# A change to a kernel

A Trainium2 kernel in Tile for eight cores. Each change is traced through the code before it is run; then its result is given, and at the end why.

## The inputs

From the reference program:

~~~python
D_MODEL = 2048
BATCH = 1
SEQ = 128
DEPTH = 2
DEC_BATCH = 1
DEC_SEQ = 512
PAST_LEN = 128
GRID_W = 64
N_DIR = 2
EPS = 1e-6
ROPE_BASE = 10000.0
GLA_HEADS = 6
GLA_DK = 64
GLA_DV = 128
GLA_WIDTH = GLA_HEADS * GLA_DV
GLA_QK_WIDTH = GLA_HEADS * GLA_DK
GLA_LORA = 16
GLA_CHUNK = 64
GLA_GATE_NORM = 16.0
GLA_LOG_DECAY_MIN = -1.0
CM_GROUPS = 4
CM_GROUP_DIM = 128
CM_WIDTH = CM_GROUPS * CM_GROUP_DIM
CM_CHUNK = 128
RW_HEADS = 12
RW_HEAD_DIM = 64
RW_WIDTH = RW_HEADS * RW_HEAD_DIM
RW_DECAY_LORA = 64
RW_ICLR_LORA = 64
RW_GN_EPS = 64e-5
MIX_WIDTH = GLA_WIDTH + CM_WIDTH + RW_WIDTH
SPLIT_SIZES = (GLA_QK_WIDTH, GLA_QK_WIDTH, GLA_WIDTH, GLA_WIDTH, GLA_LORA,
               CM_WIDTH, CM_WIDTH, CM_WIDTH,
               RW_WIDTH, RW_WIDTH, RW_WIDTH, RW_WIDTH, RW_DECAY_LORA, RW_ICLR_LORA)
IN_WIDTH = 7056
kernel_name = 'hybrid_gla_chunkmlp_rwkv7_dit_step'
_first_inputs = setup_float32
_narrow_inputs = setup_float32
~~~

The reference program's inputs, by name, type and shape, before any split over the cores:

~~~text
x_prompt: bfloat16 [1, 128, 2048]
x_sample: bfloat16 [1, 512, 2048]
state_gla: bfloat16 [1, 2, 2, 6, 64, 128]
state_rwkv: bfloat16 [1, 2, 2, 12, 64, 64]
c: bfloat16 [1, 2048]
c_ctx: bfloat16 [2048]
w_mod: bfloat16 [2, 2048, 6144]
b_mod: bfloat16 [2, 6144]
norm_w: bfloat16 [2, 2048]
w_in: bfloat16 [2, 2048, 7056]
w_out: bfloat16 [2, 2048, 2048]
gla_a2: bfloat16 [2, 2, 16, 384]
gla_a_bias: bfloat16 [2, 2, 384]
gla_norm_w: bfloat16 [2, 768]
cm_norm_w: bfloat16 [2, 512]
cm_ws: bfloat16 [2, 4, 128, 128]
cm_bs: bfloat16 [2, 4, 128]
rw_w0: bfloat16 [2, 2, 768]
rw_w2: bfloat16 [2, 2, 64, 768]
rw_a0: bfloat16 [2, 2, 768]
rw_a2: bfloat16 [2, 2, 64, 768]
rw_kk: bfloat16 [2, 768]
rw_ka: bfloat16 [2, 768]
rw_rk: bfloat16 [2, 12, 64]
rw_gn_w: bfloat16 [2, 768]
final_norm_w: bfloat16 [2048]
~~~

## The kernel

This version passes the check below. Parts that the changes do not touch are left out, as marked.

~~~python
import numpy as np
import ml_dtypes
from contextlib import ExitStack
from concourse import mybir
import concourse.bass as bass
ACT = mybir.ActivationFunctionType
ALU = mybir.AluOpType
BF = mybir.dt.bfloat16
F32 = mybir.dt.float32
I32 = mybir.dt.int32
NCORE = 8
T = 640
NT = 5
# ... lines 14 to 18 left out
def _consts():
# ... lines 20 to 24 left out
    c["ident"] = np.eye(128)
    c["tri"] = np.concatenate([
# ... lines 27 to 40 left out
    c["mask"] = np.concatenate(ms, axis=1)
    c["id2"] = (q[:, None] == i[None, :])
    c["ones2"] = np.stack([b == 0, b == 1], axis=1)
    c["ones"] = np.ones((128, 2))
    c["cent"] = np.eye(128) - same / 64.0
    m = np.arange(128)
    mm = m % 64
    rot = np.where(mm % 32 < 16, mm + 16, mm - 16)
    c["eq"] = (p[:, None] == mm[None, :])
    c["rq"] = (p[:, None] == rot[None, :])
    c["ek"] = (p[:, None] == 64 + mm[None, :])
    c["rk_"] = (p[:, None] == 64 + rot[None, :])
    c["bo"] = same
# ... lines 54 to 56 left out
    row, col = t // 64, t % 64
    ang = np.zeros((64, 512))
    for ch in range(64):
        pos = row if ch < 32 else col
        ang[ch] = pos * inv[ch % 16]
    sgn = np.where(np.arange(64) % 32 < 16, -1.0, 1.0)
    cos = np.concatenate([np.ones((64, 128)), np.cos(ang)], axis=1)
# ... lines 64 to 69 stand in the diff
        o += v.shape[1]
    arr = np.concatenate([v.astype(np.float32) for v in c.values()], axis=1)
    return arr.astype(ml_dtypes.bfloat16), off
def kernel(tc, ins, outs):
    with ExitStack() as es:
        _build(es, tc, ins, outs)
def _build(es, tc, ins, outs):
    nc = tc.nc
    es.enter_context(nc.allow_low_precision(reason="bf16 data"))
# ... lines 79 to 90 stand in the diff
    pid = nc.partition_id()
    def tab(vals):
        e = vals[0]
        slope = vals[1] - vals[0]
        if slope:
            e = e + slope * pid
        for j in range(1, 8):
            d = vals[j] - vals[j - 1] - slope
            if d:
                e = e + d * ((pid + (8 - j)) >> 3)
        return nc.s_assert_within(e, min(vals), max(vals), skip_runtime_bounds_check_because="a table over the 8 core indices") if not isinstance(e, int) else e
    def PB():
        return pb.tile([128, 1024], F32, name="pbt")
    def PS(dt=F32):
        return psm.tile([128, 512 if dt == F32 else 1024], dt, name="pst")
    def V(t, lo, n):
        return t[:, lo:lo + n]
    mm = nc.tensor.matmul
    arr, off = _consts()
# ... lines 110 to 116 stand in the diff
    ident = cc_("ident")
# ... lines 118 to 194 stand in the diff
        return tab([a + 64 * c for c in R]), tab(second)
# ... lines 196 to 219 stand in the diff
                src = v[:, :, o:o + n] if isinstance(o, int) else v[:, :, bass.ds(o, n)]
                nc.sync.dma_start(out=t[:, :, lo:lo + n], in_=src)
            d[nm] = t
        return d
    def load_wout(l):
        t = wp.tile([128, 8, 2, 256], BF, name="wout")
        v = ins["w_out"][l]
        cs = bass.ds(256 * pid, 256)
# ... lines 228 to 278 stand in the diff
        for d_ in range(2):
            nc.vector.tensor_scalar(PC[:, 2 + d_:3 + d_], col("rw_a0", 2 * l + d_), 0.5, None, ALU.mult)
        nc.vector.tensor_tensor(PC[:, 4:5], col("rw_gn_w", l), MK[:, 0:1], ALU.mult)
# ... lines 282 to 300 stand in the diff
        for t in range(NT):
            nc.tensor.transpose(p[:, t * 128:(t + 1) * 128], xin[:, t, j * 128:(j + 1) * 128], ident)
        nc.vector.tensor_copy(xT[:, j, :], p[:, 0:T])
    cr = ROW["cond"]
    sc_t = cst.tile([128, 32], F32, name="sc_t")
    nc.scalar.activation(sc_t[:], PR[:, cr:cr + 32], ACT.Tanh, scale=0.5)
# ... lines 307 to 327 stand in the diff
        it = tp.tile([128, 10], I32, name="rs_i")
        y = tp.tile([128, 10], F32, name="rs_y")
        tt = tp.tile([128, 10], F32, name="rs_t")
        nc.vector.tensor_scalar(xs[:, 0:n], ps, scale, eps, ALU.mult, op)
        nc.vector.tensor_scalar(it[:, 0:n], xs[:, 0:n].bitcast(I32), 1, None, ALU.logical_shift_right)
        nc.vector.tensor_scalar(y[:, 0:n].bitcast(I32), it[:, 0:n], -1.0, float(0x5F3759DF), ALU.mult, ALU.add)
        nc.vector.tensor_scalar(xs[:, 0:n], xs[:, 0:n], -0.5, None, ALU.mult)
        for _ in range(3):
            nc.vector.tensor_tensor(tt[:, 0:n], y[:, 0:n], y[:, 0:n], ALU.mult)
            nc.vector.tensor_tensor(tt[:, 0:n], tt[:, 0:n], xs[:, 0:n], ALU.mult)
            nc.vector.scalar_tensor_tensor(y[:, 0:n], tt[:, 0:n], 1.5, y[:, 0:n], ALU.add, ALU.mult)
        return y
    def stats(pieces, nh, rhs_n):
        p = PS()
        for t in range(NT):
            for i, (sq, rhs) in enumerate(pieces):
                mm(p[:, t * nh:(t + 1) * nh], lhsT=sq[:, t * 128:(t + 1) * 128], rhs=rhs,
                   start=i == 0, stop=i == len(pieces) - 1)
        return p[:, 0:NT * nh]
    def bcast(y, nh):
        rep = tp.tile([128, NT, 128], BF, name="rep")
        w = 128 // nh
        nc.vector.tensor_copy(rep[:].rearrange("p t (h w) -> p (t h) w", w=w),
                              y[:, 0:NT * nh].unsqueeze(2).to_broadcast([128, NT * nh, w]))
        p = PB()
        for t in range(NT):
            mm(p[:, t * 128:(t + 1) * 128], lhsT=rep[:, t, :], rhs=ident, start=True, stop=True)
        return p[:, 0:T]
    def gather(dst, src, pat, tag):
        with tc.collective(replica_groups=GR, shared_outs=[dst], sems=1) as cc:
            (recv,) = cc.sems
# ... lines 359 to 368 stand in the diff
        gather(every[:], mine[:], "R p j -> S p R j", tag)
        tot = tp.tile([128, NT], F32, name="sst")
        nc.vector.tensor_reduce(tot[:], every[:].rearrange("p r j -> p j r"), mybir.AxisListType.X, ALU.add)
        y = rsqrt_small(tot[:], NT, 1.0 / 2048.0, 1e-6)
        return bcast(y, 1)
    MT = cst.tile([128, 2, NCH, 128], BF, name="MT")
    nc.gpsimd.memset(MT[:], 0.0)
    ZB = cst.tile([128, 128], BF, name="ZB")
    nc.gpsimd.memset(ZB[:], 0.0)
    TW = cst.tile([128, T], BF, name="TW")
    nc.gpsimd.memset(TW[64:65, :], 1.0)
    LO = cst.tile([128, T], BF, name="LO")
    nc.gpsimd.memset(LO[0:32, :], 1.0)
    lnq = cst.tile([128, 1], F32, name="lnq")
    nc.gpsimd.memset(lnq[:], float(np.log(0.125)))
    def make_h(l, M):
        hT = big.tile([128, 8, 2, T], BF, name="xch")
# ... lines 386 to 392 stand in the diff
                                        ALU.mult, ALU.add)
        gather(hT[:], h[:], "R p j f -> S p R j f", f"h{l}")
        return hT
    def proj_(hT, w, n=128):
        p = PB()
        for kt in range(16):
            for a, b in ((0, 512), (512, T)):
                mm(p[0:n, a:b], lhsT=w[:, kt, 0:n], rhs=hT[:, kt // 2, kt % 2, a:b], start=kt == 0, stop=kt == 15)
        return p[0:n, 0:T]
    def sb(name, shape=(128, T), dt=BF):
        n = int(np.prod(shape[1:]))
        if n == T:
            if dt == F32:
                t = rf.tile([128, T], F32, name="rf")
            else:
                t = ro.tile([128, T], BF, name="ro")
            if len(shape) == 2:
                return t[:]
            if len(shape) == 3:
                return t[:].rearrange("p (a b) -> p a b", a=shape[1])
            return t[:].rearrange("p (a b c) -> p a b c", a=shape[1], b=shape[2])
        return st.tile(list(shape), dt, name=name)
    ps_ = [slice(0, 64), slice(64, 128)]
    tri = [cc_("tri", 256 * d, 256) for d in range(2)]
    def silu_gate(p, name):
        tg = sb(name + "t", dt=BF)
        g = sb(name + "g")
        nc.scalar.activation(tg[:], p, ACT.Tanh, scale=0.5)
        nc.scalar.activation(g[:], p, ACT.Copy, scale=0.5)
# ... lines 422 to 432 stand in the diff
        nc.vector.tensor_copy(AL[64:128, :], p[64:128, :])
        p = proj(W["K"])
        k = sb("k")
        nc.any.tensor_copy(k[:], p)
        sqk = sb("sqk")
        nc.scalar.activation(sqk[:], p, ACT.Square, scale=col("rw_kk", l))
        kk = sb("kk")
        nc.vector.tensor_scalar(kk[:], k[:], col("rw_kk", l), None, ALU.mult)
        y = rsqrt_small(stats([(sqk, cc_("ones2"))], 2, 2), 10, 1.0, 1e-24, ALU.max)
        kkn = sb("kkn")
        nc.vector.tensor_tensor(kkn[:], kk[:], bcast(y, 2), ALU.mult)
        p = proj(W["R"])
        r = sb("r")
        nc.any.tensor_copy(r[:], p)
        p = proj(W["V"])
# ... lines 448 to 450 left out
        p = PS(BF)
        for t in range(NT):
            nc.tensor.transpose(p[:, t * 128:(t + 1) * 128], v[:, t * 128:(t + 1) * 128], ident)
        nc.any.tensor_copy(VT[:].rearrange("p t n -> p (t n)"), p[:, 0:T])
        AR, BT, KT, EE, KD = [], [], [], [], []
        for d in range(2):
            p = PB()
            for t in range(NT):
                mm(p[:, t * 128:(t + 1) * 128], lhsT=TW[0:65, t * 128:(t + 1) * 128], rhs=S["W2"][0:65, d, :],
# ... lines 460 to 463 left out
            nc.vector.tensor_scalar(lw[:].rearrange("p t n -> p (t n)"), tw[:], -0.5 * C0, -0.5 * C0, ALU.mult, ALU.add)
            p = PB()
            for a, b in ((0, 512), (512, T)):
                mm(p[:, a:b], lhsT=S["A2"][64:128, d, :], rhs=AL[64:128, a:b], start=True, stop=True)
            ti = sb(f"ti")
            nc.scalar.activation(ti[:], p[:, 0:T], ACT.Tanh, scale=0.5, bias=PC[:, 2 + d:3 + d])
            icn = sb(f"icn")
            nc.vector.tensor_scalar(icn[:], ti[:], -0.5, -0.5, ALU.mult, ALU.add)
            kf = sb(f"kf")
            nc.vector.tensor_scalar(kf[:], ti[:], PC[:, 0:1], PC[:, 1:2], ALU.mult, ALU.add)
# ... lines 474 to 478 left out
            for t in range(NT):
                mm(pi[:, t * 128:(t + 1) * 128], lhsT=lw[:, t, :], rhs=tri[d][:, 0:128], start=True, stop=True)
# ... lines 481 to 487 left out
            for t in range(NT):
                mm(pe[:, t * 128:(t + 1) * 128], lhsT=lw[:, t, :], rhs=tri[d][:, 128:256], start=True, stop=True)
# ... lines 490 to 495 left out
            kt_ = sb(f"kt{d}")
            nc.vector.tensor_tensor(kt_[:], kd[:], eN[:], ALU.mult)
            AR.append(ar); BT.append(bt); KT.append(kt_); EE.append(ee); KD.append(kd)
        ks = sb("ks")
        nc.vector.tensor_tensor(ks[:], KD[0][:], KD[1][:], ALU.add)
        rks = sb("rks")
        nc.vector.tensor_tensor(rks[:], r[:], ks[:], ALU.mult)
        p = PB()
        for a, b in ((0, 512), (512, T)):
            mm(p[:, a:b], lhsT=S["RKB"][:], rhs=rks[:, a:b], start=True, stop=True)
        bon = sb("bon")
        nc.vector.tensor_tensor(bon[:], v[:], p[:, 0:T], ALU.mult)
        MA, X, RH, TOK = [], [], [], []
# ... lines 509 to 515 stand in the diff
                p = PS(BF)
                nc.tensor.transpose(p[:, 0:128], AR[d][:, 0, ts], ident)
                nc.tensor.transpose(p[:, 128:256], BT[d][:, ts], ident)
                nc.tensor.transpose(p[:, 256:384], KT[d][:, ts], ident)
                nc.any.tensor_copy(rhs_t[:, d, :, 0:64], p[:, 0:128].rearrange("p (h n) -> p h n", h=2))
                nc.any.tensor_copy(tok[:, d].rearrange("p a n -> p (a n)"), p[:, 128:384])
                for h in range(2):
                    hs = ps_[h]
                    p = PS()
                    for q in range(2):
                        c0 = t * 128 + q * 64
                        cs = slice(c0, c0 + 64)
                        po = p[ps_[q], :]
                        mm(po[:, 0:128].rearrange("p (a n) -> p a n", a=2), lhsT=BT[d][hs, cs], rhs=AR[d][hs, :, cs],
                           start=True, stop=True)
                        mm(po[:, 128:256].rearrange("p (a n) -> p a n", a=2), lhsT=KT[d][hs, cs], rhs=AR[d][hs, :, cs],
                           start=True, stop=True)
                        mm(po[:, 256:320], lhsT=AR[d][hs, 0, cs], rhs=BT[d][hs, cs], start=True, stop=True)
                    nc.vector.tensor_tensor(ma[:, d, h, :], p[:, 0:320], cc_("mask", 320 * d, 320), ALU.mult)
            p = PS()
            for d in range(2):
                for h in range(2):
                    u = d * 2 + h
                    for q in range(2):
                        mm(p[ps_[q], u * 64:(u + 1) * 64], lhsT=ma[ps_[q], d, h, 128:192],
                           rhs=VT[ps_[q], t, h * 64:(h + 1) * 64], start=True, stop=True)
            nc.any.tensor_copy(rhs_t[:].rearrange("p d h n -> p (d h) n")[:, :, 64:128],
                               p[:, 0:256].rearrange("p (u n) -> p u n", u=4))
# ... lines 544 to 550 stand in the diff
                pv = p[:, 0:512].rearrange("p (u a n) -> p u a n", u=4, a=2)
                for u in range(4):
                    for q in range(2):
# ... lines 554 to 560 stand in the diff
                    nc.any.tensor_copy(Qn[:, :, 0, :], pv[:, :, 0, :])
                Q = [[Qn[ps_[q], u, 0, :] for u in range(4)] for q in range(2)]
                QT = [[Qn[ps_[q], u, 1, :] for u in range(4)] for q in range(2)]
                p = PS()
                for u in range(4):
                    for q in range(2):
# ... lines 567 to 573 stand in the diff
            for u in range(4):
                for q in range(2):
                    mm(p[ps_[q], u * 128:(u + 1) * 128], lhsT=TT[ps_[q], u, :], rhs=rv[ps_[q], u, :], start=True, stop=True)
            x = sb(f"x{t}", (128, 4, 128))
            nc.any.tensor_copy(x[:].rearrange("p u n -> p (u n)"), p[:, 0:512])
            for q in range(2):
                c = 2 * t + q
                cs = slice(c * 64, c * 64 + 64)
                p = PS()
                pv = p[:, 0:256].rearrange("p (d a n) -> p d a n", d=2, a=2)
                for d in range(2):
                    mm(pv[:, d, 0, :], lhsT=ident, rhs=AR[d][:, 1, cs], start=True, stop=False)
# ... lines 586 to 588 left out
                    for h in range(2):
                        u = 2 * d + h
                        mm(pv[ps_[h], d, 1, :], lhsT=ident[ps_[q], ps_[q]], rhs=ident[ps_[q], ps_[q]], start=True, stop=False)
                        mm(pv[ps_[h], d, 1, :], lhsT=x[ps_[q], u, 0:64], rhs=tok[ps_[q], d, 0, h * 64:(h + 1) * 64],
                           start=False, stop=True)
                nc.any.tensor_copy(rh[:, :, cs], pv[:, :, 0, :])
                for h in range(2):
                    nc.any.tensor_copy(MT[ps_[h], :, c, h * 64:(h + 1) * 64], pv[ps_[h], :, 1, :])
            MA.append(ma); X.append(x); TOK.append(tok)
        SS = sb("SS", (128, 2, NCH, 128))
        SF = sb("SF", (128, 2, 128))
        for d in range(2):
            for first, n in ((0, 2), (2, 8)):
# ... lines 602 to 606 left out
                else:
                    nc.gpsimd.tensor_copy(SS[:, d, order[0], :], S["SIT"][:, d, :])
        def sstep(d, c, dst):
            t, q = c // 2, c % 2
            p = PS()
# ... lines 612 to 628 left out
        SM = tp.tile([128, 256], BF, name="SM")
        p = PS(BF)
        for d in range(2):
            nc.tensor.transpose(p[:, d * 128:(d + 1) * 128], SF[:, d, :], ident)
# ... lines 633 to 636 left out
        for q in range(2):
            p = PS()
            for t in range(NT):
                c = 2 * t + q
                cs = slice(c * 64, c * 64 + 64)
                po = p[:, t * 64:(t + 1) * 64]
                for d in range(2):
                    mm(po, lhsT=SS[:, d, c, :], rhs=rh[:, d, cs], start=d == 0, stop=False)
# ... lines 645 to 653 left out
        for a, b in ((0, 512), (512, T)):
            mm(p[:, a:b], lhsT=cc_("cent"), rhs=yb[:, a:b], start=True, stop=True)
# ... lines 656 to 658 left out
        nc.scalar.activation(ysq[:], p[:, 0:T], ACT.Square)
        y = rsqrt_small(stats([(ysq, cc_("ones2"))], 2, 2), 10, 1.0 / 64.0, 64e-5)
        yn = sb("yn")
        nc.vector.scalar_tensor_tensor(yn[:], yc[:], PC[:, 4:5], bcast(y, 2), ALU.mult, ALU.mult)
        nc.vector.tensor_tensor(yn[:], yn[:], bon[:], ALU.add)
        def cm(vT, sqs, u, wst, bs, nw, rows, vcols, out):
            vt = sb("cmvt", (128, NT, 128))
            p = PS(BF)
            for t in range(NT):
                nc.tensor.transpose(p[:, t * 128:(t + 1) * 128], vT[:, t * 128:(t + 1) * 128], ident)
            y = rsqrt_small(stats(sqs, 1, 1), NT, 1.0 / 128.0, 1e-6)
            nc.vector.tensor_tensor(vt[:], p[:, 0:T].rearrange("p (t n) -> p t n", n=128),
                                    y[:, 0:NT].unsqueeze(2).to_broadcast([128, NT, 128]), ALU.mult)
# ... lines 672 to 674 left out
            nc.vector.scalar_tensor_tensor(out[rows, :].rearrange("p (t n) -> p t n", n=128),
                                           p[rows, 0:T].rearrange("p (t n) -> p t n", n=128), nw[rows, :],
                                           bs[rows, :].unsqueeze(1).to_broadcast([bs[rows, :].shape[0], NT, 128]),
                                           ALU.mult, ALU.add)
            nc.vector.tensor_tensor(out[rows, :], out[rows, :], u[rows, :], ALU.mult)
        hi = slice(64, 128)
        sq1, sq2 = sb("cms1"), sb("cms2")
        nc.gpsimd.tensor_tensor(sq1[hi, :], k[hi, :], k[hi, :], ALU.mult)
        nc.gpsimd.tensor_tensor(sq2[hi, :], v[hi, :], v[hi, :], ALU.mult)
        cmo = sb("cmo")
        cm(k, [(sq1[hi, :], cc_("ones", 0, 1)[hi, :]), (sq2[hi, :], cc_("ones", 0, 1)[hi, :])], r, S["WST"][:, 1, :],
# ... lines 686 to 692 stand in the diff
        qk = sb("qk")
        nc.any.tensor_copy(qk[:], p)
        p = proj(W["GV"])
        gv = sb("gv")
        nc.any.tensor_copy(gv[:], p)
        VG = sb("VG", (128, NT, 128))
        p = PS(BF)
        for t in range(NT):
            nc.tensor.transpose(p[:, t * 128:(t + 1) * 128], gv[:, t * 128:(t + 1) * 128], ident)
        nc.any.tensor_copy(VG[:].rearrange("p t n -> p (t n)"), p[:, 0:T])
        p = PB()
        for t in range(NT):
            mm(p[:, t * 128:(t + 1) * 128], lhsT=LO[0:17, t * 128:(t + 1) * 128],
               rhs=S["GA2"][0:17].rearrange("p d n -> p (d n)"), start=True, stop=True)
# ... lines 707 to 713 left out
        for t in range(NT):
            for d in range(2):
                mm(p[ps_[d], t * 128:(t + 1) * 128], lhsT=la[:, t, d * 64:(d + 1) * 64], rhs=tri[d][:, 0:128],
# ... lines 717 to 725 left out
        for e_, r_, ex, nm in (("eq", "rq", eb, "qt"), ("ek", "rk_", enb, "ktg")):
            p1, p2 = PB(), PB()
            for a, b in ((0, 512), (512, T)):
                mm(p1[:, a:b], lhsT=cc_(e_), rhs=qk[:, a:b], start=True, stop=True)
                mm(p2[:, a:b], lhsT=cc_(r_), rhs=qk[:, a:b], start=True, stop=True)
            t1, t2, o = sb("rt1"), sb("rt2"), sb(nm)
            nc.vector.tensor_tensor(t1[:], p1[:, 0:T], cc_("cos"), ALU.mult)
            nc.vector.tensor_tensor(t2[:], p2[:, 0:T], cc_("sin"), ALU.mult)
            nc.vector.tensor_tensor(t1[:], t1[:], t2[:], ALU.add)
            nc.vector.tensor_tensor(o[:], t1[:], ex[:], ALU.mult)
            qkt.append(o)
        qt, kg = qkt
        AGm = sb("AGm", (128, 2, NT, 64))
        for d in range(2):
            p = PS()
            for t in range(NT):
                for q in range(2):
                    cs = slice(t * 128 + q * 64, t * 128 + q * 64 + 64)
                    mm(p[ps_[q], t * 64:(t + 1) * 64], lhsT=kg[ps_[d], cs], rhs=qt[ps_[d], cs], start=True, stop=True)
            nc.vector.tensor_tensor(AGm[:, d], p[:, 0:320].rearrange("p (t n) -> p t n", n=64),
                                    cc_("mask", 320 * d + 64, 64).unsqueeze(1).to_broadcast([128, NT, 64]), ALU.mult)
        KTT = sb("KTT", (128, NT, 128))
        p = PS(BF)
        for t in range(NT):
            nc.tensor.transpose(p[:, t * 128:(t + 1) * 128], kg[:, t * 128:(t + 1) * 128], ident)
        nc.any.tensor_copy(KTT[:].rearrange("p t n -> p (t n)"), p[:, 0:T])
        NG = sb("NG", (128, NCH, 128))
        for q in range(2):
            for t in range(NT):
                c = 2 * t + q
                p = PS()
# ... lines 757 to 759 left out
        for d in range(2):
            for first, n in ((0, 2), (2, 8)):
# ... lines 762 to 766 left out
                else:
                    nc.gpsimd.tensor_copy(SG[ps_[d], order[0], :], S["SGI"][ps_[d], :])
                for i, c in enumerate(order):
# ... lines 770 to 775 left out
                    nc.vector.scalar_tensor_tensor(dst, SG[ps_[d], c, :], eg[ps_[d], c:c + 1], NG[ps_[d], c, :],
                                                   ALU.mult, ALU.add)
        og = sb("og")
        osq = sb("osq")
        for q in range(2):
            p = PS()
            for t in range(NT):
                c = 2 * t + q
                cs = slice(c * 64, c * 64 + 64)
                po = p[:, t * 64:(t + 1) * 64]
                mm(po, lhsT=SG[:, c, :], rhs=qt[:, cs], start=True, stop=False)
# ... lines 787 to 790 left out
            nc.scalar.activation(osq[:].rearrange("p (t q n) -> p t q n", q=2, n=64)[:, :, q, :], pv, ACT.Square)
        y = rsqrt_small(stats([(osq, cc_("ones", 0, 1))], 1, 1), NT, 1.0 / 128.0, 1e-6)
        on = sb("on")
        nc.vector.scalar_tensor_tensor(on[:], og[:], PC[:, 6:7], bcast(y, 1), ALU.mult, ALU.mult)
        sqv = sb("cms1")
        nc.gpsimd.tensor_tensor(sqv[:], qk[:], qk[:], ALU.mult)
        cmg = sb("cmo")
# ... lines 798 to 806 stand in the diff
            p = PB()
            for kt in range(16):
                for a, b in ((0, 512), (512, T)):
                    mm(p[:, a:b], lhsT=wout[:, kt // 2, kt % 2, j * 128:(j + 1) * 128], rhs=OT[:, kt // 2, kt % 2, a:b],
                       start=kt == 0, stop=kt == 15)
            for cd, a, b in SEGS:
                nc.vector.scalar_tensor_tensor(xT[:, j, a:b], p[:, a:b], M[:, 4 + j, cd:cd + 1], xT[:, j, a:b],
# ... lines 814 to 833 stand in the diff
        nc.vector.scalar_tensor_tensor(yT[:, j, :], xT[:, j, :], col("final", j), bc, ALU.mult, ALU.mult)
    yt = t1p.tile([128, NT, 256], BF, name="xin")
    for j in range(2):
        p = PS(BF)
        for t in range(NT):
            nc.tensor.transpose(p[:, t * 128:(t + 1) * 128], yT[:, j, t * 128:(t + 1) * 128], ident)
        nc.any.tensor_copy(yt[:, :, j * 128:(j + 1) * 128], p[:, 0:T].rearrange("p (t n) -> p t n", n=128))
    YA = big.tile([128, 8, NT, 256], BF, name="xch")
    gather(YA[:], yt[:], "R p t n -> S p R t n", "y")
    nc.sync.dma_start(out=outs[0][0].rearrange("p (s n) -> p s n", s=8), in_=YA[:, :, 0, :])
    for t in range(4):
        nc.sync.dma_start(out=outs[1][0, t * 128:(t + 1) * 128, :].rearrange("p (s n) -> p s n", s=8), in_=YA[:, :, t + 1, :])
~~~

## The check

Each version is built for the chip and then run in the instruction-level simulator with its race detector on. The run must end, and the outputs must be finite and agree with the reference within bounds. A version can fail by a data race, a semaphore race, a deadlock, NaN or inf, wrong values, a read of memory that it has not written, or a refusal by the build. The simulator fills memory that was never written with NaN and refuses most reads of bytes that still belong to an earlier tile. Tile gives a tile its slot at its first write; tiles of one tag take their slots in the order in which the code first writes them, while other ready work may be reordered; a deadlock over slots is found when the kernel is built. The race detector takes semaphore waits and drains, with what follows from them, as order. Queue order serves between TensorE's matmuls and transposes, except in the row-tile case below; on another engine it does not order a compute instruction's write after an earlier compute instruction's read, whatever the distance. It also counts as data races, when nothing orders them, two engines on one PSUM bank and 32-partition quadrant, reads included; two matmuls from different row tiles of one tiling mode into one bank and quadrant; and two Pool instructions in which different Q7 cores both read or both write the same 16 partitions, the cores being counted from each operand's start partition. A wait on an engine's compute instruction covers its earlier compute instructions. Most reads of SBUF or PSUM bytes last written under another tensor's name are refused, padding included.

## Change 1, to the kernel above

~~~diff
--- before.py
+++ after.py
@@ -64,6 +64,7 @@
     sin = np.concatenate([np.zeros((64, 128)), np.sin(ang) * sgn[:, None]], axis=1)
     c["cos"] = np.concatenate([cos, cos], axis=0)
     c["sin"] = np.concatenate([sin, sin], axis=0)
+    c = {k: c[k] for k in ("ident", "ones", "ones2", "tri", "bo", "cent", "id2", "mask", "eq", "rq", "ek", "rk_", "cos", "sin")}
     off, o = {}, 0
     for k, v in c.items():
         off[k] = (o, v.shape[1])
@@ -79,12 +80,14 @@
     GR = [list(range(NCORE))]
     cst = es.enter_context(tc.sbuf_pool(name="cst", bufs=1))
     wp = es.enter_context(tc.sbuf_pool(name="wp", bufs=1))
+    wp2 = es.enter_context(tc.sbuf_pool(name="wp2", bufs=2))
     wm_p = es.enter_context(tc.sbuf_pool(name="wm", bufs=2))
     big = es.enter_context(tc.sbuf_pool(name="bigs", bufs=1))
     st = es.enter_context(tc.sbuf_pool(name="st", bufs=1))
-    ro = es.enter_context(tc.sbuf_pool(name="ro", bufs=28))
+    ro = es.enter_context(tc.sbuf_pool(name="ro", bufs=26))
     rf = es.enter_context(tc.sbuf_pool(name="rf", bufs=2))
     tp = es.enter_context(tc.sbuf_pool(name="tp", bufs=2))
+    qp = es.enter_context(tc.sbuf_pool(name="qp", bufs=4))
     t1p = es.enter_context(tc.sbuf_pool(name="t1p", bufs=1))
     pb = es.enter_context(tc.psum_pool(name="pb", bufs=2))
     psm = es.enter_context(tc.psum_pool(name="psm", bufs=4))
@@ -110,7 +113,8 @@
     cdram = nc.inline_tensor(arr)
     CW = arr.shape[1]
     C = cst.tile([128, CW], BF, name="C")
-    nc.scalar.dma_start(out=C[:], in_=cdram[:, :])
+    CE = off["tri"][0]
+    nc.sync.dma_start(out=C[:, 0:CE], in_=cdram[:, 0:CE])
     def cc_(k, lo=0, n=None):
         o, w = off[k]
         return C[:, o + lo:o + (w if n is None else lo + n)]
@@ -118,77 +122,83 @@
     mk = np.zeros((8, 128, 4), np.float32)
     for c in range(8):
         mk[c, :64, 0] = 1.0
-        mk[c, 64:, 0] = 1.0 if c < 4 else 0.0
-        mk[c, 64:, 1] = 0.0 if c < 4 else 1.0
+        mk[c, 64:, 0] = 1.0 if c >= 4 else 0.0
+        mk[c, 64:, 1] = 0.0 if c >= 4 else 1.0
         mk[c, :, 2] = 1.0 if c < 6 else 0.0
         mk[c, :, 3] = 0.0 if c < 6 else 1.0
     mkd = nc.inline_tensor(mk)
     MK = cst.tile([128, 4], F32, name="MK")
-    nc.scalar.dma_start(out=MK[:], in_=mkd[bass.ds(pid, 1), :, :].rearrange("a p c -> (a p) c"))
+    nc.sync.dma_start(out=MK[:], in_=mkd[bass.ds(pid, 1), :, :].rearrange("a p c -> (a p) c"))
     R = list(range(8))
     own64 = [64 * c for c in R]
-    sec64 = [512 + 64 * (c & 3) for c in R]
+    sec64 = [256 + 64 * c for c in R]
     glaH = [min(c, 5) for c in R]
     cmG = [128 * max(c - 6, 0) for c in R]
-    cmR = [64 * c for c in R]
+    cmR = [64 * (c ^ 4) for c in R]
     prm = cst.tile([128, 128], BF, name="prm")
     nc.vector.memset(prm[:], 0.0)
     ROW = {}
     rr = [0]
-    def addrow(name, n):
+    def addrow(name, n, at=None):
+        if at is not None:
+            rr[0] = at
         ROW[name] = rr[0]
         rr[0] += n
         return ROW[name]
-    for nm in ("rw_a0",):
-        r0 = addrow(nm, 4)
-        v = ins[nm].rearrange("l d n -> (l d) n")
-        nc.scalar.dma_start(out=prm[r0:r0 + 4, 0:64], in_=v[:, bass.ds(tab(own64), 64)])
-        nc.scalar.dma_start(out=prm[r0:r0 + 4, 64:128], in_=v[:, bass.ds(tab(sec64), 64)])
+    def load_wmod(l, parts, r_=None):
+        v = ins["w_mod"][l].rearrange("(kt p) n -> p kt n", p=128)
+        r_ = r_ or {}
+        for s in parts:
+            t = wm_p.tile([128, 16, 256], BF, name="wmod")
+            nc.sync.dma_start(out=t[:], in_=v[:, :, bass.ds(256 * pid + 2048 * s, 256)])
+            r_[s] = t
+        return r_
+    def two(v):
+        return v.rearrange("r (a n) -> r a n", n=64)
+    def pair_rows(v, r0, n):
+        w = v.rearrange("r (g n) -> r g n", n=64)
+        nc.sync.dma_start(out=prm[r0:r0 + n, :].rearrange("r (a n) -> r a n", a=2), in_=w[:, bass.ds(pid, 2, step=4), :])
+    r0 = addrow("cond", 32)
+    nc.sync.dma_start(out=prm[r0:r0 + 16, :], in_=ins["c_ctx"][:].rearrange("(k n) -> k n", k=16))
+    nc.sync.dma_start(out=prm[r0 + 16:r0 + 32, :], in_=ins["c"].rearrange("b (k n) -> (b k) n", k=16))
+    r0 = addrow("b_mod", 12)
+    for l in range(2):
+        nc.sync.dma_start(out=prm[r0 + 6 * l:r0 + 6 * l + 6, :],
+                          in_=ins["b_mod"][l].rearrange("(s g j n) -> s g j n", s=3, j=2, n=128)[:, bass.ds(pid, 1)]
+                          .rearrange("s g j n -> s (g j) n"))
+    r0 = addrow("norm_w", 4)
+    nc.sync.dma_start(out=prm[r0:r0 + 4, :], in_=ins["norm_w"].rearrange("l (g j n) -> l g j n", j=2, n=128)[:, bass.ds(pid, 1)]
+                      .rearrange("l g j n -> l (g j) n"))
+    xin = t1p.tile([128, NT, 256], BF, name="xin")
+    cs256 = bass.ds(256 * pid, 256)
+    nc.sync.dma_start(out=xin[:, 0, :], in_=ins["x_prompt"][0, :, cs256])
+    nc.sync.dma_start(out=xin[:, 1:5, :], in_=ins["x_sample"][0, :, cs256].rearrange("(t p) n -> p t n", p=128))
+    wmod0 = load_wmod(0, (0, 1))
+    r0 = addrow("rw_a0", 4, 64)
+    pair_rows(ins["rw_a0"].rearrange("l d n -> (l d) n"), r0, 4)
     for nm in ("rw_kk", "rw_ka", "rw_gn_w"):
         r0 = addrow(nm, 2)
-        v = ins[nm]
-        nc.scalar.dma_start(out=prm[r0:r0 + 2, 0:64], in_=v[:, bass.ds(tab(own64), 64)])
-        nc.scalar.dma_start(out=prm[r0:r0 + 2, 64:128], in_=v[:, bass.ds(tab(sec64), 64)])
+        pair_rows(ins[nm], r0, 2)
     r0 = addrow("rw_rk", 2)
-    v = ins["rw_rk"].rearrange("l h n -> l (h n)")
-    nc.scalar.dma_start(out=prm[r0:r0 + 2, 0:64], in_=v[:, bass.ds(tab(own64), 64)])
-    nc.scalar.dma_start(out=prm[r0:r0 + 2, 64:128], in_=v[:, bass.ds(tab(sec64), 64)])
+    pair_rows(ins["rw_rk"].rearrange("l h n -> l (h n)"), r0, 2)
     r0 = addrow("gla_norm", 2)
-    nc.scalar.dma_start(out=prm[r0:r0 + 2, :], in_=ins["gla_norm_w"][:, bass.ds(tab([128 * h for h in glaH]), 128)])
+    nc.sync.dma_start(out=prm[r0:r0 + 2, :], in_=ins["gla_norm_w"][:, bass.ds(tab([128 * h for h in glaH]), 128)])
     r0 = addrow("cmG", 2)
-    nc.scalar.dma_start(out=prm[r0:r0 + 2, :], in_=ins["cm_norm_w"][:, bass.ds(tab(cmG), 128)])
+    nc.sync.dma_start(out=prm[r0:r0 + 2, :], in_=ins["cm_norm_w"][:, bass.ds(tab(cmG), 128)])
     r0 = addrow("cmR", 2)
-    nc.scalar.dma_start(out=prm[r0:r0 + 2, 64:128], in_=ins["cm_norm_w"][:, bass.ds(tab(cmR), 64)])
-    r0 = addrow("norm_w", 4)
-    for l in range(2):
-        nc.scalar.dma_start(out=prm[r0 + 2 * l:r0 + 2 * l + 2, :],
-                            in_=ins["norm_w"][l, bass.ds(256 * pid, 256)].rearrange("(j n) -> j n", j=2))
-    r0 = addrow("b_mod", 12)
-    for l in range(2):
-        for s in range(3):
-            nc.scalar.dma_start(out=prm[r0 + 6 * l + 2 * s:r0 + 6 * l + 2 * s + 2, :],
-                                in_=ins["b_mod"][l, bass.ds(256 * pid + 2048 * s, 256)].rearrange("(j n) -> j n", j=2))
+    nc.sync.dma_start(out=prm[r0:r0 + 2, 64:128], in_=ins["cm_norm_w"][:, bass.ds(tab(cmR), 64)])
     r0 = addrow("final", 2)
-    nc.scalar.dma_start(out=prm[r0:r0 + 2, :],
-                        in_=ins["final_norm_w"][bass.ds(256 * pid, 256)].rearrange("(j n) -> j n", j=2))
-    r0 = addrow("cond", 32)
-    nc.scalar.dma_start(out=prm[r0:r0 + 16, :], in_=ins["c_ctx"][:].rearrange("(k n) -> k n", k=16))
-    nc.scalar.dma_start(out=prm[r0 + 16:r0 + 32, :], in_=ins["c"].rearrange("b (k n) -> (b k) n", k=16))
-    pp_ = PS(BF)
-    nc.tensor.transpose(pp_[:, 0:128], prm[:], ident)
+    nc.sync.dma_start(out=prm[r0:r0 + 2, :],
+                      in_=ins["final_norm_w"][bass.ds(256 * pid, 256)].rearrange("(j n) -> j n", j=2))
     PR = cst.tile([128, 128], F32, name="PR")
-    nc.vector.tensor_copy(PR[:], pp_[:, 0:128])
+    NE = ROW["rw_a0"]
+    for lo, hi_ in ((0, 64), (64, 128)):
+        pp_ = PS(BF)
+        nc.tensor.transpose(pp_[:, 0:64], prm[lo:hi_, :], ident[lo:hi_, lo:hi_])
+        nc.vector.tensor_copy(PR[:, lo:hi_], pp_[:, 0:64])
     def col(name, i=0):
         r = ROW[name] + i
         return PR[:, r:r + 1]
-    def load_wmod(l):
-        v = ins["w_mod"][l].rearrange("(kt p) n -> p kt n", p=128)
-        r_ = []
-        for s in range(3):
-            t = wm_p.tile([128, 16, 256], BF, name="wmod")
-            nc.sync.dma_start(out=t[:], in_=v[:, :, bass.ds(256 * pid + 2048 * s, 256)])
-            r_.append(t)
-        return r_
     t4 = [0, 0, 0, 0, 1, 1, 1, 1]
     oG = [0 if c < 6 else c - 5 for c in R]
     def offs(a, second):
@@ -196,24 +206,24 @@
     WSPEC = {
         "WA": [(0, 128, lambda: 6928)],
         "K": [(0, 64, lambda: tab([4624 + o for o in own64])),
-              (64, 64, lambda: tab([4624 + sec64[c] if c < 4 else 2832 + 64 * c for c in R]))],
+              (64, 64, lambda: tab([4624 + sec64[c] if c >= 4 else 3088 + 64 * c for c in R]))],
         "R": [(0, 64, lambda: tab([3856 + o for o in own64])),
-              (64, 64, lambda: tab([3856 + sec64[c] if c < 4 else 2320 + 64 * c for c in R]))],
+              (64, 64, lambda: tab([3856 + sec64[c] if c >= 4 else 2576 + 64 * c for c in R]))],
         "V": [(0, 64, lambda: tab([5392 + o for o in own64])),
-              (64, 64, lambda: tab([5392 + sec64[c] if c < 4 else 2832 + 64 * (c ^ 1) for c in R]))],
+              (64, 64, lambda: tab([5392 + sec64[c] if c >= 4 else 3088 + 64 * (c ^ 1) for c in R]))],
         "LO": [(0, 16, lambda: 2304)],
         "QK": [(0, 64, lambda: tab([64 * c if c < 6 else 2832 + 128 * (c - 6) for c in R])),
                (64, 64, lambda: tab([384 + 64 * c if c < 6 else 2896 + 128 * (c - 6) for c in R]))],
         "GV": [(0, 128, lambda: tab([768 + 128 * c if c < 6 else 2320 + 128 * (c - 6) for c in R]))],
         "GG": [(0, 128, lambda: tab([1536 + 128 * c if c < 6 else 3344 + 128 * (c - 6) for c in R]))],
         "RG": [(0, 64, lambda: tab([6160 + o for o in own64])),
-               (64, 64, lambda: tab([6160 + sec64[c] if c < 4 else 3344 + 64 * c for c in R]))],
+               (64, 64, lambda: tab([6160 + sec64[c] if c >= 4 else 3600 + 64 * c for c in R]))],
     }
     WORD = ["WA", "K", "R", "V", "LO", "QK", "GV", "RG", "GG"]
-    def load_win(l):
+    def load_win(l, names, d=None):
         v = ins["w_in"][l].rearrange("(kt p) n -> p kt n", p=128)
-        d = {}
-        for nm in WORD:
+        d = {} if d is None else d
+        for nm in names:
             t = wp.tile([128, 16, 16 if nm == "LO" else 128], BF, name="w" + nm)
             for lo, n, f in WSPEC[nm]:
                 o = f()
@@ -228,51 +238,54 @@
         nc.sync.dma_start(out=t[:, 0:6, 1, :], in_=v[0:768, cs].rearrange("(s p) n -> p s n", p=128))
         nc.sync.dma_start(out=t[:, 6:8, 1, :], in_=v[768:1024, cs].rearrange("(s p) n -> p s n", p=128))
         nc.sync.dma_start(out=t[0:64, :, 0, :], in_=v[1280:1792, cs].rearrange("(s p) n -> p s n", p=64))
-        nc.sync.dma_start(out=t[64:128, 0:4, 0, :], in_=v[1792:2048, cs].rearrange("(s p) n -> p s n", p=64))
-        nc.sync.dma_start(out=t[64:128, 4:8, 0, :], in_=v[1024:1280, cs].rearrange("(s p) n -> p s n", p=64))
+        nc.sync.dma_start(out=t[64:128, 0:4, 0, :], in_=v[1024:1280, cs].rearrange("(s p) n -> p s n", p=64))
+        nc.sync.dma_start(out=t[64:128, 4:8, 0, :], in_=v[1792:2048, cs].rearrange("(s p) n -> p s n", p=64))
         return t
     def load_small(l):
         d = {}
-        W2 = wp.tile([128, 2, 128], BF, name="W2")
-        A2 = wp.tile([128, 2, 128], BF, name="A2")
-        for lo, tb in ((0, own64), (64, sec64)):
-            o = bass.ds(tab(tb), 64)
-            nc.scalar.dma_start(out=W2[0:64, :, lo:lo + 64], in_=ins["rw_w2"][l].rearrange("d r n -> r d n")[:, :, o])
-            nc.scalar.dma_start(out=W2[64:65, :, lo:lo + 64], in_=ins["rw_w0"][l:l + 1][:, :, o])
-            nc.scalar.dma_start(out=A2[64:128, :, lo:lo + 64], in_=ins["rw_a2"][l].rearrange("d r n -> r d n")[:, :, o])
-        GA2 = wp.tile([128, 2, 64], BF, name="GA2")
+        W2 = wp2.tile([128, 2, 128], BF, name="W2")
+        A2 = wp2.tile([128, 2, 128], BF, name="A2")
+        hp = bass.ds(pid, 2, step=4)
+        for d_ in range(2):
+            nc.sync.dma_start(out=W2[0:64, d_].rearrange("r (a n) -> r a n", a=2),
+                              in_=ins["rw_w2"][l, d_].rearrange("r (g n) -> r g n", n=64)[:, hp, :])
+            nc.sync.dma_start(out=A2[64:128, d_].rearrange("r (a n) -> r a n", a=2),
+                              in_=ins["rw_a2"][l, d_].rearrange("r (g n) -> r g n", n=64)[:, hp, :])
+            nc.sync.dma_start(out=W2[64:65, d_].rearrange("r (a n) -> r a n", a=2),
+                              in_=ins["rw_w0"][l, d_:d_ + 1].rearrange("r (g n) -> r g n", n=64)[:, hp, :])
+        GA2 = wp2.tile([128, 2, 64], BF, name="GA2")
         o = bass.ds(tab([64 * h for h in glaH]), 64)
-        nc.scalar.dma_start(out=GA2[0:16], in_=ins["gla_a2"][l].rearrange("d r n -> r d n")[:, :, o])
-        nc.scalar.dma_start(out=GA2[16:17], in_=ins["gla_a_bias"][l:l + 1][:, :, o])
-        BSG = wp.tile([128, 128], BF, name="BSG")
+        nc.sync.dma_start(out=GA2[0:16], in_=ins["gla_a2"][l].rearrange("d r n -> r d n")[:, :, o])
+        nc.sync.dma_start(out=GA2[16:17], in_=ins["gla_a_bias"][l:l + 1][:, :, o])
+        BSG = wp2.tile([128, 128], BF, name="BSG")
         gG = bass.ds(tab([max(c - 6, 0) for c in R]), 1)
-        gR = bass.ds(tab([c >> 1 for c in R]), 1)
-        nc.scalar.dma_start(out=BSG[:], in_=ins["cm_bs"][l, gG, :].to_broadcast([128, 128]))
-        BSR = wp.tile([128, 128], BF, name="BSR")
-        nc.scalar.dma_start(out=BSR[:], in_=ins["cm_bs"][l, gR, :].to_broadcast([128, 128]))
-        WS = wp.tile([128, 2, 128], BF, name="WS")
-        nc.scalar.dma_start(out=WS[:, 0, :], in_=ins["cm_ws"][l, gG, :, :].rearrange("a i j -> (a i) j"))
-        nc.scalar.dma_start(out=WS[:, 1, :], in_=ins["cm_ws"][l, gR, :, :].rearrange("a i j -> (a i) j"))
+        gR = bass.ds(tab([(c ^ 4) >> 1 for c in R]), 1)
+        nc.sync.dma_start(out=BSG[:], in_=ins["cm_bs"][l, gG, :].to_broadcast([128, 128]))
+        BSR = wp2.tile([128, 128], BF, name="BSR")
+        nc.sync.dma_start(out=BSR[:], in_=ins["cm_bs"][l, gR, :].to_broadcast([128, 128]))
+        WS = wp2.tile([128, 2, 128], BF, name="WS")
+        nc.sync.dma_start(out=WS[:, 0, :], in_=ins["cm_ws"][l, gG, :, :].rearrange("a i j -> (a i) j"))
+        nc.sync.dma_start(out=WS[:, 1, :], in_=ins["cm_ws"][l, gR, :, :].rearrange("a i j -> (a i) j"))
         p = PS(BF)
-        WST = wp.tile([128, 2, 128], BF, name="WST")
+        WST = wp2.tile([128, 2, 128], BF, name="WST")
         for i in range(2):
             nc.tensor.transpose(p[:, i * 128:(i + 1) * 128], WS[:, i, :], ident)
         nc.any.tensor_copy(WST[:].rearrange("p a n -> p (a n)"), p[:, 0:256])
-        SI = wp.tile([128, 2, 128], BF, name="SI")
+        SI = wp2.tile([128, 2, 128], BF, name="SI")
         nc.gpsimd.memset(SI[:], 0.0)
-        for lo, b0 in ((0, [c for c in R]), (64, [8 + (c & 3) for c in R])):
-            nc.scalar.dma_start(out=SI[lo:lo + 64, :, lo:lo + 64],
+        for lo, b0 in ((0, [c for c in R]), (64, [4 + c for c in R])):
+            nc.sync.dma_start(out=SI[lo:lo + 64, :, lo:lo + 64],
                                 in_=ins["state_rwkv"][0, l, :, bass.ds(tab(b0), 1), :, :].rearrange("d a v k -> v (d a) k"))
         p = PS(BF)
         for i in range(2):
             nc.tensor.transpose(p[:, i * 128:(i + 1) * 128], SI[:, i, :], ident)
-        SIT = wp.tile([128, 2, 128], BF, name="SIT")
+        SIT = wp2.tile([128, 2, 128], BF, name="SIT")
         nc.any.tensor_copy(SIT[:].rearrange("p a n -> p (a n)"), p[:, 0:256])
-        SGI = wp.tile([128, 128], BF, name="SGI")
+        SGI = wp2.tile([128, 128], BF, name="SGI")
         for d_ in range(2):
-            nc.scalar.dma_start(out=SGI[64 * d_:64 * d_ + 64, :],
+            nc.sync.dma_start(out=SGI[64 * d_:64 * d_ + 64, :],
                                 in_=ins["state_gla"][0, l, d_, bass.ds(tab(glaH), 1), :, :].rearrange("a k v -> (a k) v"))
-        PC = wp.tile([128, 16], F32, name="PC")
+        PC = wp2.tile([128, 16], F32, name="PC")
         ka = col("rw_ka", l)
         nc.vector.tensor_scalar(PC[:, 0:1], ka, 0.5, None, ALU.mult)
         nc.vector.tensor_scalar(PC[:, 1:2], ka, -0.5, 1.0, ALU.mult, ALU.add)
@@ -282,19 +295,13 @@
         nc.vector.tensor_tensor(PC[:, 5:6], col("cmR", l), MK[:, 1:2], ALU.mult)
         nc.vector.tensor_tensor(PC[:, 6:7], col("gla_norm", l), MK[:, 2:3], ALU.mult)
         nc.vector.tensor_tensor(PC[:, 7:8], col("cmG", l), MK[:, 3:4], ALU.mult)
-        RKB = wp.tile([128, 128], BF, name="RKB")
+        RKB = wp2.tile([128, 128], BF, name="RKB")
         nc.vector.tensor_tensor(PC[:, 8:9], col("rw_rk", l), MK[:, 0:1], ALU.mult)
         nc.vector.tensor_scalar(RKB[:], cc_("bo"), PC[:, 8:9], None, ALU.mult)
         nc.vector.tensor_scalar(BSG[:], BSG[:], MK[:, 3:4], None, ALU.mult)
         nc.vector.tensor_scalar(BSR[:], BSR[:], MK[:, 1:2], None, ALU.mult)
         d.update(W2=W2, A2=A2, GA2=GA2, BSG=BSG, BSR=BSR, WST=WST, SIT=SIT, SGI=SGI, PC=PC, RKB=RKB)
         return d
-    xin = t1p.tile([128, NT, 256], BF, name="xin")
-    cs256 = bass.ds(256 * pid, 256)
-    nc.sync.dma_start(out=xin[:, 0, :], in_=ins["x_prompt"][0, :, cs256])
-    nc.sync.dma_start(out=xin[:, 1:5, :], in_=ins["x_sample"][0, :, cs256].rearrange("(t p) n -> p t n", p=128))
-    wmod0 = load_wmod(0)
-    win = [load_win(0), None]
     xT = cst.tile([128, 2, T], F32, name="xT")
     for j in range(2):
         p = PS(BF)
@@ -307,21 +314,22 @@
     nc.vector.tensor_scalar(sc_t[:], sc_t[:], 0.5, 0.5, ALU.mult, ALU.add)
     SC = cst.tile([128, 2, 16], BF, name="SC")
     nc.vector.tensor_tensor(SC[:].rearrange("p a k -> p (a k)"), sc_t[:], PR[:, cr:cr + 32], ALU.mult)
-    def modulation(l, wmod):
-        p = PS()
-        for s in range(3):
+    MOD = [cst.tile([128, 6, 2], F32, name=f"mod{l}") for l in range(2)]
+    def modulation(l, wmod, parts):
+        M = MOD[l]
+        for s in parts:
+            p = PS()
             for j in range(2):
-                b = s * 2 + j
                 for kt in range(16):
-                    mm(p[:, 2 * b:2 * b + 2], lhsT=wmod[s][:, kt, j * 128:(j + 1) * 128], rhs=SC[:, :, kt],
+                    mm(p[:, 2 * j:2 * j + 2], lhsT=wmod[s][:, kt, j * 128:(j + 1) * 128], rhs=SC[:, :, kt],
                        start=kt == 0, stop=kt == 15)
-        M = cst.tile([128, 6, 2], F32, name=f"mod{l}")
-        bm = ROW["b_mod"] + 6 * l
-        nc.vector.tensor_tensor(M[:], p[:, 0:12].rearrange("p (b c) -> p b c", c=2),
-                                PR[:, bm:bm + 6].unsqueeze(2).to_broadcast([128, 6, 2]), ALU.add)
-        for j in range(2):
-            nw = col("norm_w", 2 * l + j)
-            nc.vector.tensor_scalar(M[:, 2 + j, :], M[:, 2 + j, :], 1.0, nw, ALU.add, ALU.mult)
+            bm = ROW["b_mod"] + 6 * l + 2 * s
+            nc.vector.tensor_tensor(M[:, 2 * s:2 * s + 2, :], p[:, 0:4].rearrange("p (b c) -> p b c", c=2),
+                                    PR[:, bm:bm + 2].unsqueeze(2).to_broadcast([128, 2, 2]), ALU.add)
+            if s == 1:
+                for j in range(2):
+                    nw = col("norm_w", 2 * l + j)
+                    nc.vector.tensor_scalar(M[:, 2 + j, :], M[:, 2 + j, :], 1.0, nw, ALU.add, ALU.mult)
         return M
     def rsqrt_small(ps, n, scale, eps, op=ALU.add):
         xs = tp.tile([128, 10], F32, name="rs_x")
@@ -359,10 +367,10 @@
             inc = cc.remote_dma_broadcast_einops(dst, src, remote_sem=recv, repeat=pat)
             cc.wait_inc(recv, inc, acquire=[dst])
     def rms(tag):
-        sq = t1p.tile([128, 2, T], BF, name="xsq")
+        sq = [sb("xsq0"), sb("xsq1")]
         for j in range(2):
-            nc.scalar.activation(sq[:, j, :], xT[:, j, :], ACT.Square)
-        p = stats([(sq[:, 0, :], cc_("ones", 0, 1)), (sq[:, 1, :], cc_("ones", 0, 1))], 1, 1)
+            nc.scalar.activation(sq[j], xT[:, j, :], ACT.Square)
+        p = stats([(sq[0], cc_("ones", 0, 1)), (sq[1], cc_("ones", 0, 1))], 1, 1)
         mine = tp.tile([128, NT], F32, name="ssm")
         every = tp.tile([128, 8, NT], F32, name="sse")
         nc.vector.tensor_copy(mine[:], p)
@@ -386,7 +394,7 @@
         bc = rms(f"r{l}")
         h = t1p.tile([128, 2, T], BF, name="hmine")
         for j in range(2):
-            tmp = t1p.tile([128, T], F32, name="htmp")
+            tmp = sb("htmp", dt=F32)
             nc.vector.tensor_tensor(tmp[:], xT[:, j, :], bc, ALU.mult)
             for cd, a, b in SEGS:
                 nc.vector.tensor_scalar(h[:, j, a:b], tmp[:, a:b], M[:, 2 + j, cd:cd + 1], M[:, j, cd:cd + 1],
@@ -422,11 +430,11 @@
         o = sb(name)
         nc.vector.scalar_tensor_tensor(o[:], tg[:], 1.0, g[:], ALU.add, ALU.mult)
         return o
-    def layer(l, hT, W, S, M, wout):
+    def layer(l, hT, W, S, M, wout, wm, wm_next):
         PC = S["PC"]
         def proj(w, n=128):
             return proj_(hT, w, n)
-        OM = t1p.tile([128, 2, T], BF, name="OM")
+        OM = [sb("OM0"), sb("OM1")]
         p = proj(W["WA"])
         nc.scalar.activation(TW[0:64, :], p[0:64, :], ACT.Tanh)
         AL = sb("AL")
@@ -509,7 +517,7 @@
         rh = sb("rh", (128, 2, T))
         for t in range(NT):
             ts = slice(t * 128, (t + 1) * 128)
-            rhs_t = sb(f"rhs", (128, 2, 2, 128))
+            rhs_t = sb(f"rhs{t}", (128, 2, 2, 128))
             tok = sb(f"tok{t}", (128, 2, 2, 128))
             ma = sb(f"ma{t}", (128, 2, 2, 320))
             for d in range(2):
@@ -544,7 +552,7 @@
             mav = ma[:].rearrange("p d h n -> p (d h) n")
             Q = [[mav[ps_[q], u, 256:320] for u in range(4)] for q in range(2)]
             QT = [[mav[ps_[q], u, 0:64] for u in range(4)] for q in range(2)]
-            TT = tp.tile([128, 4, 64], BF, name="TT")
+            TT = qp.tile([128, 4, 64], BF, name="TT")
             nc.vector.tensor_tensor(TT[:], mav[:, :, 0:64], cc_("id2").unsqueeze(1).to_broadcast([128, 4, 64]), ALU.add)
             for i in range(1, 6):
                 p = PS()
@@ -554,7 +562,7 @@
                         mm(pv[ps_[q], u, 0, :], lhsT=QT[q][u], rhs=Q[q][u], start=True, stop=True)
                         if i < 5:
                             mm(pv[ps_[q], u, 1, :], lhsT=Q[q][u], rhs=QT[q][u], start=True, stop=True)
-                Qn = tp.tile([128, 4, 2, 64], BF, name="Qn")
+                Qn = qp.tile([128, 4, 2, 64], BF, name="Qn")
                 if i < 5:
                     nc.any.tensor_copy(Qn[:].rearrange("p u a n -> p (u a n)"), p[:, 0:512])
                 else:
@@ -567,7 +575,7 @@
                         po = p[ps_[q], u * 64:(u + 1) * 64]
                         mm(po, lhsT=ident[ps_[q], ps_[q]], rhs=TT[ps_[q], u, :], start=True, stop=False)
                         mm(po, lhsT=Q[q][u], rhs=TT[ps_[q], u, :], start=False, stop=True)
-                TT = tp.tile([128, 4, 64], BF, name="TT")
+                TT = qp.tile([128, 4, 64], BF, name="TT")
                 nc.any.tensor_copy(TT[:].rearrange("p u n -> p (u n)"), p[:, 0:256])
             p = PS()
             rv = rhs_t[:].rearrange("p d h n -> p (d h) n")
@@ -686,7 +694,7 @@
            S["BSR"], PC[:, 5:6], hi, hi, cmo)
         nc.vector.tensor_tensor(yn[hi, :], yn[hi, :], cmo[hi, :], ALU.add)
         rg = silu_gate(proj(W["RG"]), "rg")
-        nc.vector.tensor_tensor(OM[:, 0, :], yn[:], rg[:], ALU.mult)
+        nc.vector.tensor_tensor(OM[0], yn[:], rg[:], ALU.mult)
         p = proj(W["LO"], 16)
         nc.vector.tensor_copy(LO[0:16, :], p)
         p = proj(W["QK"])
@@ -798,9 +806,13 @@
         cm(qk, [(sqv, cc_("ones", 0, 1))], gv, S["WST"][:, 0, :], S["BSG"], PC[:, 7:8], slice(0, 128), slice(0, 128), cmg)
         nc.vector.tensor_tensor(on[:], on[:], cmg[:], ALU.add)
         gg = silu_gate(proj(W["GG"]), "gg")
-        nc.vector.tensor_tensor(OM[:, 1, :], on[:], gg[:], ALU.mult)
+        nc.vector.tensor_tensor(OM[1], on[:], gg[:], ALU.mult)
+        modulation(l, wm, (2,))
+        if wm_next is not None:
+            modulation(l + 1, wm_next, (0, 1))
         OT = big.tile([128, 8, 2, T], BF, name="xch")
-        gather(OT[:], OM[:], "R p j f -> S p R j f", f"o{l}")
+        for j in range(2):
+            gather(OT[:, :, j, :], OM[j], "R p f -> S p R f", f"o{l}{j}")
         SA = t1p.tile([128, 8, 256], BF, name="SA")
         gather(SA[:], SM[:], "R p n -> S p R n", f"s{l}")
         for j in range(2):
@@ -814,20 +826,24 @@
                                                ALU.mult, ALU.add)
         for d in range(2):
             nc.sync.dma_start(out=outs[3][0, l, d, 0:8].rearrange("h v k -> v h k"), in_=SA[0:64, :, d * 64:(d + 1) * 64])
-            nc.sync.dma_start(out=outs[3][0, l, d, 8:12].rearrange("h v k -> v h k"), in_=SA[64:128, 0:4, d * 64:(d + 1) * 64])
+            nc.sync.dma_start(out=outs[3][0, l, d, 8:12].rearrange("h v k -> v h k"), in_=SA[64:128, 4:8, d * 64:(d + 1) * 64])
             nc.sync.dma_start(out=outs[2][0, l, d].rearrange("h k v -> k h v"), in_=SA[ps_[d], 0:6, 128:256])
-    M0 = modulation(0, wmod0)
+    nc.sync.dma_start(out=C[:, CE:CW], in_=cdram[:, CE:CW])
+    win0 = load_win(0, WORD[:2])
     S0 = load_small(0)
-    hT0 = make_h(0, M0)
+    load_win(0, WORD[2:], win0)
+    modulation(0, wmod0, (0, 1))
+    hT0 = make_h(0, MOD[0])
     wout0 = load_wout(0)
-    wmod1 = load_wmod(1)
-    layer(0, hT0, win[0], S0, M0, wout0)
-    win[1] = load_win(1)
+    load_wmod(0, (2,), wmod0)
+    S1 = load_small(1)
+    wmod1 = load_wmod(1, (0, 1))
+    win1 = load_win(1, WORD)
+    load_wmod(1, (2,), wmod1)
     wout1 = load_wout(1)
-    M1 = modulation(1, wmod1)
-    S1 = load_small(1)
-    hT1 = make_h(1, M1)
-    layer(1, hT1, win[1], S1, M1, wout1)
+    layer(0, hT0, win0, S0, MOD[0], wout0, wmod0, wmod1)
+    hT1 = make_h(1, MOD[1])
+    layer(1, hT1, win1, S1, MOD[1], wout1, wmod1, None)
     bc = rms("f")
     yT = t1p.tile([128, 2, T], BF, name="hmine")
     for j in range(2):
~~~

### Trace

1. Hunks in order.
 - Constants: the dict is reordered, so "tri" starts at column 128+2+2 = 132.
 - Pools: `wp2` (2) and `qp` (4) are new; `ro` goes from 28 to 26.
 - `C` loads in two parts.
 - Second-half roles swap between cores 0-3 and 4-7: `MK`, `sec64`, `cmR`, `WSPEC`, `load_wout`, `gR`, `SI`, `outs[3]`.
 - `prm` rows are reordered with `rw_a0` at 64, loaded with `bass.ds(pid, 2, step=4)`, and transposed in two halves.
 - `load_wmod`, `load_win` and `modulation` run in parts; `MOD` is allocated once.
 - `xsq`, `htmp` and `OM` move to `ro` and `rf`; `rhs` becomes `rhs{t}`; `TT` and `Qn` move to `qp`.
 - The output gather becomes two, one per `j`.
 - Layer 1 loads are traced before layer 0.

2. Constants. Is any printed key lost? The `cc_` names are ident, ones, ones2, tri, bo, cent, id2, mask, eq, rq, ek, rk_, cos and sin; all 14 are in the new dict. Before the second DMA only `ident` (columns 0 to 127) is read. `bo` is first read in `load_small(0)`, traced after `out=C[:, CE:CW]`. The parts 0:132 and 132:3396 meet without a gap.

3. Role swap, core 0. `sec64` is 256, head 4, and `MK[64:,0]` is 0 while `MK[64:,1]` is 1. K's second half reads 3088, as core 4 did before (2832+256); R reads 2576 = 2320+256, V 3088+64, RG 3600. `gR` = (0^4)>>1 = 2 and `cmR` = 256, core 4's former values. Core 4: `sec64` = 512, head 8; `SI` uses 4+4 = 8. Core 7: head 11, the last of 12. Output rows: `t[64:128, 0:4]` takes 1024:1280, the cm rows of cores 0-3, and 4:8 takes 1792:2048, heads 8-11. `SA[64:128, 4:8]` goes to heads 8:12. All agree.

4. Strided pairs. `bass.ds(pid, 2, step=4)` names groups pid and pid+4, at most 11 of 12. That matches `own64` and `sec64`. `W2[64:65, d_]` viewed as [1,2,64] receives [1,2,64], and row 64 is still written before `TW[0:65]` meets it.

5. `prm`. cond takes rows 0-31, b_mod 32-43, norm_w 44-47; then 64-67, six rows to 73, rw_rk 74, gla_norm 76, cmG 78, cmR 80, final 82, ending at 84. The memset covers the gaps. `b_mod` 6144 = 3·8·2·128, and the slice gives [3,2,128] against an output of [6,128]; `norm_w` gives [2,2,128] against [4,128]. Element order agrees (6l+2s+j and 2l+j), as do counts 768 and 512. Could differing dims be illegal? The Trainium skill's DMA page takes the engine count from both sides' slowest dims. Whether the builder compares shapes is not on the page, so this remains a risk.

6. Half transposes. `prm[64:128, :]` with `ident[64:128, 64:128]` gives [128,64] from partition 64, a legal row-tile start. Do two row tiles meet in one bank? Each trip makes its own `PS(BF)`, one 2 KiB bank out of four slots, so the consecutive halves use different banks.

7. `wmod`, two slots. First writes run (0,0) slot 0, (0,1) slot 1, (0,2) after `modulation(0, wmod0, (0, 1))` has read a slot, (1,0) into the other, (1,1) after `modulation(l, wm, (2,))` in layer 0, (1,2) after `modulation(l + 1, wm_next, (0, 1))`. Is there a cycle? (1,1)'s release partner needs only `wmod0[2]`; (1,2) needs reads of (1,0), which needs nothing from (1,2). It is traced before those reads, but slots are given at first write and releases wait for all accessors. The dict is extended in place, because `r_ or {}` keeps a non-empty one. No cycle.

8. Other early loads. `win1` uses single slots, each released by layer 0's projection; `wout1` waits for `wout0`'s last matmul. No layer 0 computation reads them. `S1` has the second slot of each `wp2` tag, so it needs nothing from layer 0. Its PSUM tiles are traced before layer 0's and need nothing from it.

9. `modulation` by parts. Part s writes `M[:, 2s:2s+2, :]`, and scaling occurs at s == 1 on 2+j. In one bank j=0 finishes its 16 matmuls before j=1's start clears bits, so no partial sum is lost. `M[:, 4+j]` is written before the traced output reads in the same layer.

10. `ro` with 26 slots. At d=1 of the decay loop: AL, k, kkn, r, v, VT are 6; bt, kt, kd of d=0 are 3; a trip's temporaries are about 12 with the unseen lines: about 21. In the GLA part OM0 stays until the gather, beside qk, gv, VG, la, eb, enb, qt, kg, AGm, KTT and a few temporaries: below 20. `xsq0/1` arrive when the layer is nearly empty. The printed order therefore runs in 26 slots. `rf` holds `htmp` for one trip each.

11. Split gather. `OT[:, :, j, :]` is [128,8,640] and `OM[j]` is [128,640], matching "R p f -> S p R f". Could j=0 land on `hT0` while another core projects GG? `xch` has one slot, freed only after the last read of `hT0`, and `shared_outs=[dst]` names the shared bytes. The pieces are disjoint and each is acquired by its own `wait_inc`. Matmuls over `kt` read both afterwards.

12. Space, bytes per partition. cst 20,924; wp 41,472; wp2 2·4,416 = 8,832; wm 16,384; bigs 20,480; st 46,592 with five `rhs`; ro 33,280; rf 5,120; tp 4,304; qp 6,144; t1p 9,216. The sum is 212,748. The Trainium skill gives about 208 KiB usable, about 212,800. Growth over the passing version is 4,096+4,416+3,072−4·2,560 = 1,344. Small tiles in left-out lines and padding may use the remaining bytes, under 100, so the printed lines neither prove a refusal nor exclude it. The cut to 26 slots saves 2,560, without which it would not fit.

13. `rhs{t}`, `TT`, `Qn`. Only names and slot counts change; `rv = rhs_t[:]` reads the same trip's tile, whose halves 0:64 and 64:128 are both copied first.

14. Weighing. No certain fault was found. The riskiest access is the two-part write of `OT` over `hT`'s slot, closed by `shared_outs=[dst]` with `cc.wait_inc(recv, inc, acquire=[dst])`. The remaining doubt is a build refusal over the thin SBUF margin or the split-shape DMAs. The forecast is a pass.

Verdict before the run: it passes the check (chance of passing: 69 in 100).

### Result

The version was refused by the build.

~~~text
ValueError: Not enough space for pool "t1p" with 9 kb per partition, max_allocated=0 in MemoryType.SB. There was 8.5625 kb per partition left
Pool allocated at kernel.py:100
~~~

## Trying a fix

The message gives 9 kb, 9,216 bytes, as the demand of t1p: xin 2,560, hmine 2,560 and SA 4,096. 8.5625 kb, 8,768 bytes, was left after the earlier pools, so 448 bytes are missing. Step 12 left this open at a margin of under 100 bytes; padding and left-out small tiles likely take the rest. The change adds 4,416 by wp2, 4,096 by rhs{t} and 3,072 by moving TT (512) and Qn (1,024) from two slots to qp's four, and gives back 10,240 by ro, xsq, htmp and OM: net 1,344. The line bufs=4 for qp oversteps. At least 448 bytes must be freed. Three slots free 1,536 and still exceed the former two. Cutting ro again would thin its live-tile margin; cutting wp2 would undo the early small loads.

~~~diff
--- before.py
+++ after.py
@@ -88,5 +88,5 @@
     rf = es.enter_context(tc.sbuf_pool(name="rf", bufs=2))
     tp = es.enter_context(tc.sbuf_pool(name="tp", bufs=2))
-    qp = es.enter_context(tc.sbuf_pool(name="qp", bufs=4))
+    qp = es.enter_context(tc.sbuf_pool(name="qp", bufs=3))
     t1p = es.enter_context(tc.sbuf_pool(name="t1p", bufs=1))
     pb = es.enter_context(tc.psum_pool(name="pb", bufs=2))
~~~

qp falls from 6,144 to 4,608 bytes, so t1p finds 10,304 bytes for its 9,216 and 1,088 remain. Each squaring trip holds only the previous and the new TT and Qn, which two slots served before, so three bring no slot cycle. What remains is what the refusal may have hidden: 26 ro slots with OM0 and xsq in them, the wmod order over two slots, and the split gather. The trace found these sound, which makes a pass likely. Chance of passing: 77 in 100.

The patched version passed the check.

The run confirms that the freed space clears the refusal: the patched version builds and passes with three `qp` slots, though it was not run on a chip. The patch cures the fault for the check. It gives up one of the two slots that the change added for `TT` and for `Qn`, hence some room for overlap. By step 10's count `ro` could be cut instead, which no printed run tested. The first cause guessed at padding and left-out tiles, and marked it as likely.

## Why change 1 failed

The rule that decides the case is the allocator's: the SBUF pools open together must fit in the usable bytes per partition, with each SBUF tile's bytes per partition rounded up to 32. The raw tiles, with `ar` and `SG` (declared in left-out lines) sized from their printed uses, total 212,748. Rounding adds 100 in `cst` (`C` 24, `MK` 16, two `mod` 32, `lnq` 28) and 240 in `tp` (120 per slot), giving 213,088. The Trainium skill's SBUF page leaves about 208 KiB, about 212,800 bytes, so these tiles alone exceed it by over 200. The rest of the 448 missing bytes is likely further tiles in left-out lines.

Before the change the pools fitted with about 896 bytes spare, by the same arithmetic, and the net growth used up more than that.

On a chip. The build refuses this version, so no program exists and nothing reaches a chip.

The trace in hindsight. Step 12 went wrong. It added raw bytes, got a margin of under 100, and concluded that "the printed lines neither prove a refusal nor exclude it". Padding was mentioned but not added: rounding `C`, `MK`, `mod0`, `mod1`, `lnq`, the four `rs_` tiles, `ssm` and `sst` up to 32 bytes costs 340, more than the margin. The growth of 1,344 was right.

Step 14 then called a negative margin "thin" and forecast a pass. The split-shape DMAs feared in steps 5 and 14 also stand in the patched version, which built and ran. The patched version keeps `ro` at 26 slots, and it passed, so step 10's conclusion that the order runs in 26 slots holds.

To carry over. When a change trades pool slots near the SBUF limit, add each pool with every tile rounded up to 32 bytes per slot before comparing with about 212,800. A raw margin of a few hundred bytes is no margin when many tiles are tiny.
